# A change to a kernel

A Trainium2 kernel in raw Bass. Each change is traced through the code before it is run; then its result is given, and at the end why.

## The inputs

From the reference program:

~~~python
D_MODEL = 1024
BATCH = 1
SEQ = 512
DEPTH = 2
RMS_EPS = 1e-6
L2_EPS = 1e-6
CHUNK = 64
CONV_K = 4
GDN_HEADS = 4
GDN_DK = 128
GDN_DV = 128
HGRN_HEADS = 4
HGRN_DK = 128
HGRN_DV = 128
RET_HEADS = 4
RET_DK = D_MODEL // RET_HEADS
RET_DV = 2 * RET_DK
ROPE_BASE = 10000.0
N_GROUPS = 4
EXPERTS_PER_GROUP = 4
N_EXPERTS = N_GROUPS * EXPERTS_PER_GROUP
D_EXPERT = 256
TOP_K_INNER = 2
N_EVEN = (DEPTH + 1) // 2
N_ODD = DEPTH // 2
GDN_QK_W = GDN_HEADS * GDN_DK
GDN_V_W = GDN_HEADS * GDN_DV
GDN_CONV_W = 2 * GDN_QK_W + GDN_V_W
HGRN_K_W = HGRN_HEADS * HGRN_DK
HGRN_V_W = HGRN_HEADS * HGRN_DV
EVEN_SPLITS = (GDN_CONV_W, GDN_V_W, GDN_HEADS, GDN_HEADS, HGRN_K_W, HGRN_K_W, HGRN_V_W, HGRN_V_W)
EVEN_IN = sum(EVEN_SPLITS)
EVEN_MIX_W = GDN_V_W + HGRN_V_W
RET_QK_W = RET_HEADS * RET_DK
RET_V_W = RET_HEADS * RET_DV
ODD_SPLITS = (RET_QK_W, RET_QK_W, RET_V_W, RET_V_W)
ODD_IN = sum(ODD_SPLITS)
ODD_MIX_W = RET_V_W
kernel_name = 'hybrid_gdn_hgrn2_retnet_hmoe'
def setup_inputs(seed: int = 0) -> dict:
    key = jax.random.key(seed)
    ks = jax.random.split(key, 24)
    f32 = jnp.float32
    def normal(k, shape, scale):
        return scale * jax.random.normal(k, shape, f32)
    def gain(k, shape):
        return 1.0 + 0.02 * jax.random.normal(k, shape, f32)
    dt = jnp.exp(jax.random.uniform(ks[6], (N_EVEN, GDN_HEADS), f32, math.log(1e-3), math.log(1e-1)))
    return {
        'x': normal(ks[0], (BATCH, SEQ, D_MODEL), 1.0),
        'norm_mix_w': gain(ks[1], (DEPTH, D_MODEL)),
        'norm_ffn_w': gain(ks[2], (DEPTH, D_MODEL)),
        'even_w_in': normal(ks[3], (N_EVEN, D_MODEL, EVEN_IN), D_MODEL ** -0.5),
        'gdn_conv_w': normal(ks[4], (N_EVEN, CONV_K, GDN_CONV_W), CONV_K ** -0.5),
        'gdn_a_log': jnp.log(jax.random.uniform(ks[5], (N_EVEN, GDN_HEADS), f32, 1.0, 16.0)),
        'gdn_dt_bias': dt + jnp.log(-jnp.expm1(-dt)),
        'gdn_norm_w': gain(ks[7], (N_EVEN, GDN_DV)),
        'hgrn_lb_logits': normal(ks[8], (DEPTH + 1, HGRN_K_W), 0.1),
        'hgrn_norm_w': gain(ks[9], (N_EVEN, HGRN_DV)),
        'even_w_out': normal(ks[10], (N_EVEN, EVEN_MIX_W, D_MODEL), EVEN_MIX_W ** -0.5),
        'odd_w_in': normal(ks[11], (N_ODD, D_MODEL, ODD_IN), D_MODEL ** -0.5),
        'ret_norm_w': gain(ks[12], (N_ODD, RET_DV)),
        'odd_w_out': normal(ks[13], (N_ODD, ODD_MIX_W, D_MODEL), ODD_MIX_W ** -0.5),
        'router_c_w': normal(ks[14], (DEPTH, D_MODEL, N_GROUPS), D_MODEL ** -0.5),
        'router_c_b': normal(ks[15], (DEPTH, N_GROUPS), 0.01),
        'router_f_w': normal(ks[16], (DEPTH, D_MODEL, N_EXPERTS), D_MODEL ** -0.5),
        'router_f_b': normal(ks[17], (DEPTH, N_EXPERTS), 0.01),
        'moe_w_gate_up': normal(ks[18], (DEPTH, N_EXPERTS, D_MODEL, 2 * D_EXPERT), D_MODEL ** -0.5),
        'moe_w_down': normal(ks[19], (DEPTH, N_EXPERTS, D_EXPERT, D_MODEL), D_EXPERT ** -0.5),
        'final_norm_w': gain(ks[20], (D_MODEL,)),
    }
def setup_inputs(seed=0):
    import zlib
    import numpy as np
    out = dict(_drawn_inputs(seed))
    spreads = {}
    factors = {'hgrn_lb_logits': 8.0,
     'ret_norm_w': 4.38,
     'router_c_b': 4.778,
     'router_f_b': 4.415,
     'final_norm_w': 2.957}
    for name, (base, spread) in spreads.items():
        noise = np.random.default_rng([zlib.crc32(name.encode()), seed]).standard_normal(out[name].shape)
        drawn = base * np.exp(spread * noise) if base else spread * noise
        out[name] = jnp.asarray(drawn.astype(out[name].dtype))
    for name, factor in factors.items():
        out[name] = (out[name] * factor).astype(out[name].dtype)
    return out
~~~

## The kernel

This version passes the check below. Parts that the changes do not touch are left out, as marked.

~~~python
from contextlib import ExitStack
import concourse.bass as bass
from concourse import mybir
import numpy as np
F32 = mybir.dt.float32
F32R = mybir.dt.float32r
I32 = mybir.dt.int32
I8 = mybir.dt.int8
BF16 = mybir.dt.bfloat16
U32 = mybir.dt.uint32
ALU = mybir.AluOpType
ACT = mybir.ActivationFunctionType
AX = mybir.AxisListType
P = 128
SEQ = 512
DM = 1024
# ... lines 17 to 24 left out
NE = 16
NG = 4
EPG = 4
FE = 256
# ... lines 29 to 33 left out
SLOT_TILES = NE + 7
EMPTY = 4096.0
LEVELS = (1, 2, 4, 8, 16, 32)
DVE_LO = range(26, 36)
EVEN_COL = {"q": 0, "k": 512, "v": 1024, "z": 1536, "hq": 2056, "hf": 2568, "hi": 3080, "hg": 3592}
BLOCKS = [("even_in", n, EVEN_COL[n]) for n in ("q", "k", "v", "hf", "hi", "hq", "z", "hg")]
# ... lines 40 to 47 left out
MOE_PIECE = (4 * 10, 4 * 26 + 6 * NE)
NPIECE = 4 * len(BLOCKS) + 12 * NE
def first_piece(db):
    return 4 * db + (6 * NE if db >= MOE_AT[0] else 0)
# ... lines 52 to 54 left out
def splits_at(step):
# ... lines 56 to 58 left out
    if k == "part" and step[1] == 7:
        if step[3][0] == 0:
            return [first_piece(7) + 3] if step[2] == 0 else []
        return [first_piece(8) + step[2]]
    if k == "piece" or k == "part" and step[3][0] == 0:
        return [first_piece(step[1]) + step[2] + 3]
    return []
def dve_splits_at(step):
    k = step[0]
    if k == "part" and step[1] == 7:
        at = splits_at(step) if step[3][0] > 0 else {0: [first_piece(7) + 2], 1: [first_piece(7) + 3]}.get(step[2], [])
    elif k == "piece" or k == "part" and step[3][0] == 0:
        at = [first_piece(step[1]) + step[2] + 2]
    else:
        at = []
    return [i for i in at if i in DVE_LO]
def raw_slot(i):
    for m in MOE_PIECE:
# ... lines 77 to 88 left out
def rot_index(db):
    return [b for b, (_, w, _) in enumerate(BLOCKS) if isinstance(w, tuple) and w[0] in ("rq", "rk")].index(db)
def rotary(i):
    if any(m <= i < m + 6 * NE for m in MOE_PIECE):
        return False
    which = BLOCKS[i // 4 if i < MOE_PIECE[0] else (i - 6 * NE) // 4][1]
    return isinstance(which, tuple) and which[0] in ("rq", "rk")
def evac_engine(db):
    kind, which, _ = BLOCKS[db]
    return "dve" if kind.endswith("out") or isinstance(which, tuple) and which[0] != "rg" else "act"
def evac_count(db, t):
    return 4 * sum(evac_engine(b) == evac_engine(db) for b in range(db)) + t + 1
# ... lines 101 to 107 stand in the diff
    return {0: (0,), 1: (1, 2), 3: (3, 4), 5: (5, 6)}.get(c, ())
def schedule():
# ... lines 110 to 115 left out
    def part(db, kp, *ts):
        return ("part", db, kp, ts)
# ... lines 118 to 238 left out
def build(nc, a, out):
    ctx = ExitStack()
    with ctx:
        def sb(name, shape, dt=F32):
            return ctx.enter_context(nc.sbuf_tensor(name, shape, dt))
        def sem(name):
# ... lines 245 to 251 stand in the diff
        X = sb("x", [P, NT, DM])
        with nc.sbuf_tensor("overflow_x", [P, DM], F32) as over_xt:
            pass
        HTH = sb("hT_hi", [P, KD, SEQ], F32R)
        with nc.sbuf_tensor("overflow_y", [P, DM], F32) as over_yt:
            pass
        HTL = sb("hT_lo", [P, KD, SEQ], F32R)
# ... lines 259 to 268 left out
        S = sb("state", [P, 512])
# ... lines 270 to 274 left out
        ar = sb("arena", [P, 22528])
        idx = sb("slot_rows", [P, 2, SLOT_TILES], I32)
        cur = sb("cur_rows", [P, 4], U32)
        eid = sb("overflow_expert", [1, 8], I32)
        ps = ctx.enter_context(nc.psum_tensor("ps", [P, 8, 512], F32))
        def reg(off, n):
            return ar[:, off:off + n]
        def rounded(off, n):
            return ar_r[:, off:off + n]
        def v3(ap, k):
            return ap.rearrange("p (k n) -> p k n", k=k)
# ... lines 286 to 345 left out
        def rq_half(hh, c, low):
            return v3(rounded(0, 8192), 4)[:, 2 * c + low, DM + 512 * hh:DM + 512 * hh + 512]
# ... lines 348 to 351 left out
        def rat_half(J, low):
            return rounded(16384 + 1280 * low + (0, 512, 896, 1152)[J], SEQ - P * J)
# ... lines 354 to 374 left out
        def fin(T):
            return reg(DM * T, DM)
        zeros = reg(14336, 256).bitcast(BF16)
        hTf = v3(reg(0, 4096), 8)
        xg = v3(reg(7168, 2048), 2)
        ysb = v3(reg(9216, 2048), 2)
# ... lines 381 to 388 stand in the diff
        def squares(n):
            return reg(11264 if n else 7168, DM)
# ... lines 391 to 393 left out
        def s_(name):
            if name not in SEM:
                SEM[name] = sem(name)
            return SEM[name]
# ... lines 398 to 416 left out
        def in_turn(n, it):
            return n + 12 * (it if isinstance(it, int) else 2)
        def raw_loaded_at(n, it):
            if isinstance(it, int):
                return 16 * raw_load(in_turn(n, it))
            return it * 16 + 16 * (raw_load(in_turn(n, it)) - 2)
        def piece_src(i):
            for l in range(2):
                if MOE_PIECE[l] <= i < MOE_PIECE[l] + 6 * NE:
                    q = i - MOE_PIECE[l]
# ... lines 427 to 433 left out
            kind, which, c = BLOCKS[db]
# ... lines 435 to 448 left out
        def wait_lo(eng, i):
            eng.wait_ge(lo_dve if lo_by_dve(i) else lo_pool, lo_count(i))
# ... lines 451 to 518 left out
        RO = 12288
# ... lines 520 to 538 left out
        slots_u, slotA, slotB = (reg(RO + n, 8).bitcast(U32) for n in (1190, 1198, 2554))
# ... lines 540 to 558 left out
        w_early, w_slot, token_at = small[:, 420:428], small[:, 428:430], v3(small[:, 430:438], 2)
# ... lines 560 to 564 left out
        def overflow_sp(sp, l):
            n = overflow_flag(sp, l)
            with sp.If(n > 0):
                with sp.Fori(0, 7) as j:
                    sp.wait_ge(s_(f"ov_stored{l}"), j + 1)
# ... lines 570 to 573 left out
                    sp.dma_start(ovWg.rearrange("p k c -> p (k c)"), wg).then_inc(s_(f"ov_w{l}"), 16)
                    sp.dma_start(ovWd, wd).then_inc(s_(f"ov_w{l}"), 16)
# ... lines 576 to 580 left out
        def _(sp):
            def load_x(T):
                sp.dma_start(X[:, T, :], a["x"][0].rearrange("(T p) d -> T p d", p=P)[T]).then_inc(s_(f"x_loaded{T}"), 16)
            def load(i):
                before = raw_before(i)
                if before is not None:
                    wait_lo(sp, before)
                for l, m in enumerate(MOE_PIECE):
                    if i == m + NRAW:
                        sp.wait_ge(dense_ready, 4 * (MOE_AT[l] - 1))
                    if i == m + NRAW_MOE:
                        for q in range(2):
                            sp.wait_ge(s_(f"xg_loaded{q}"), 128 * l + 16)
                sp.dma_start(raw_at(i), piece_src(i)).then_inc(raw_loaded[RAW_SLOTS[i]], 16)
            load_x(0)
            sp.dma_start(ident[:, :], a["c_ident"]).then_inc(s_("ident_loaded"), 16)
# ... lines 597 to 607 left out
            with nc.allow_non_contiguous_dma(reason="one value of a head's norm weight per partition"):
                for dst, src in small_ones:
                    sp.dma_start(dst, src).then_inc(s_("consts_loaded"), 16)
            def moe_loads(l):
                m = MOE_PIECE[l]
                for i in range(m, m + 28):
                    load(i)
                with sp.Fori(2, NE // 2 - 1) as it:
                    for j in range(12):
                        n = m + 4 + j
                        sp.wait_ge(lo_dve, it * 12 + (lo_count(n) - 12))
                        sp.dma_start(raw_at(in_turn(n, it)), moe_src(l, it * 2, j // 6, j % 6))\
                            .then_inc(raw_loaded[RAW_SLOTS[in_turn(n, it)]], 16)
                for i in range(m + 88, m + 6 * NE):
                    load(i)
# ... lines 623 to 630 stand in the diff
                for T in range(1, NT):
                    sp.dma_start(YP[T], src[T]).then_inc(s_(f"yp_loaded{T}"), 16)
            for i in range(3, MOE_PIECE[0]):
                load(i)
            moe_loads(0)
            after = MOE_PIECE[0] + 6 * NE
# ... lines 637 to 639 left out
            overflow_sp(sp, 0)
            for i in range(after + 4, MOE_PIECE[1]):
                load(i)
            moe_loads(1)
            for i in range(MOE_PIECE[1] + 6 * NE, NPIECE):
                load(i)
            load_early_rows(1)
            overflow_sp(sp, 1)
            rows_out = out[0].rearrange("(T p) d -> T p d", p=P)
            for T in range(3):
                sp.wait_ge(s_("fin_dve"), T + 1)
                sp.dma_start(rows_out[T], fin(T)).then_inc(s_("out_stored"), 16)
            for hf in range(2):
                c = slice(512 * hf, 512 * hf + 512)
                sp.wait_ge(s_("fin_dve"), 4 + hf)
                sp.dma_start(rows_out[3][:, c], fin(3)[:, c]).then_inc(s_("out_stored"), 16)
            sp.wait_ge(s_("out_stored"), 16 * (NT + 1))
        @block.gpsimd
        def _(pool):
            L = Line(pool, "pool")
            def lo(i):
                if i >= NPIECE or lo_by_dve(i):
                    return
                pool.wait_ge(hi_done, i + 1)
                wait_spl_free(pool, i)
                pool.tensor_tensor(columns_of(i, wl[:, i % NSPL, :, :]), raw_columns(i), columns_of(i, wh[:, i % NSPL, :, :]).bitcast(F32),
                                   ALU.subtract).then_inc(lo_pool, 1)
            def first_lo(n):
                if n == 0:
                    for i in range(3):
                        lo(i)
# ... lines 671 to 679 left out
            def moe(l):
                m = MOE_PIECE[l]
                last_row = pool.to_reg(SEQ - 1)
                last_pair_row = pool.to_reg(2 * SEQ - 1)
# ... lines 684 to 687 left out
                def gather(par):
                    pool.indirect_dma_start(out=xg[:, par, :], out_offset=None, in_=hs_dram[l],
                                            in_offset=bass.IndirectOffsetOnAxis(ap=idx[:, 0, par:par + 1].bitcast(U32), axis=0),
                                            bounds_check=last_row, oob_is_err=False).then_inc(s_(f"xg_loaded{par}"), 16)
# ... lines 692 to 694 left out
                def gather_ahead(it, par):
                    pool.wait_ge(s_("xT_ready"), it * 4 + (32 * l + 2 * par + 2))
                    col = it * 2 + (2 + par)
                    col = slice(col, col + 1) if isinstance(col, int) else bass.ds(col, 1)
                    pool.tensor_copy(cur[:, par:par + 1], idx[:, 0, col].bitcast(U32)).then_inc(G, 1)
                def gather_now(it, par):
                    pool.indirect_dma_start(out=xg[:, par, :], out_offset=None, in_=hs_dram[l],
                                            in_offset=bass.IndirectOffsetOnAxis(ap=cur[:, par:par + 1], axis=0),
                                            bounds_check=last_row, oob_is_err=False).then_inc(s_(f"xg_loaded{par}"), 16)
                def scatter(it, par, g):
                    col = it * 2 + par
                    col = slice(col, col + 1) if isinstance(col, int) else bass.ds(col, 1)
                    pool.tensor_copy(cur[:, 2 + par:3 + par], idx[:, 1, col].bitcast(U32)).then_inc(G, 1)
# ... lines 708 to 710 left out
                    pool.indirect_dma_start(out=y2_dram[l], out_offset=bass.IndirectOffsetOnAxis(ap=cur[:, 2 + par:3 + par], axis=0),
                                            in_=ysb[:, par, :], in_offset=None,
                                            bounds_check=last_pair_row, oob_is_err=False).then_inc(s_(f"y_stored{par}"), 16)
# ... lines 714 to 720 left out
                def two_experts(it):
                    for par in range(2):
                        gather_ahead(it + 1, par)
                        pool.wait_ge(G, it * 4 + (28 * l + 2 * par + 3))
# ... lines 725 to 731 stand in the diff
                    for e in range(2):
                        rows = idx[:, 1, LAST + e:LAST + e + 1].bitcast(U32)
# ... lines 734 to 747 stand in the diff
                    free_last(NE // 2 - 2, par)
                free_last(NE // 2 - 1, 0)
                n = overflow_flag(pool, l)
                with pool.If(n > 0):
# ... lines 752 to 759 left out
                    with pool.Fori(0, 7) as j:
                        pool.tensor_copy(cur[:, 0:1], idx[:, 0, bass.ds(j + NE, 1)].bitcast(U32)).then_inc(s_(f"ov_cur{l}"), 1)
# ... lines 762 to 764 left out
                        pool.indirect_dma_start(out=over_x, out_offset=None, in_=hs_dram[l],
                                                in_offset=bass.IndirectOffsetOnAxis(ap=cur[:, 0:1], axis=0),
# ... lines 767 to 773 stand in the diff
                                                bounds_check=last_pair_row, oob_is_err=False).then_inc(s_(f"ov_ydma{l}"), 16)
                        pool.wait_ge(s_(f"ov_ydma{l}"), j * 16 + 16)
                        pool.nop().then_inc(s_(f"ov_stored{l}"), 1)
                for i in range(4):
                    lo(m + 6 * NE + i)
# ... lines 779 to 787 left out
            for step in SCHEDULE:
                if step[0] in ("piece", "part", "rows"):
                    for i in splits_at(step):
                        lo(i)
# ... lines 792 to 795 left out
                elif step[0] == "outnorm":
                    lo(first_piece(step[2]) + 5)
# ... lines 798 to 810 left out
                elif step[0] == "evac" and BLOCKS[step[1]][1] and isinstance(BLOCKS[step[1]][1], tuple) and BLOCKS[step[1]][1][0] == "rg":
# ... lines 812 to 817 left out
        def _(act):
            A = Line(act, "act")
            dense_reads = [0]
            def hi(i):
# ... lines 822 to 825 left out
                act.activation(columns_of(i, wh[:, i % NSPL, :, :]), raw_columns(i), ACT.Copy).then_inc(hi_done, 1)
# ... lines 827 to 902 left out
            def load_wb(n):
# ... lines 904 to 906 left out
                act.dma_start(wb(n), NORM_W[n].rearrange("(a n) -> a n", a=1).broadcast_to([P, DM])).then_inc(s_("wb_loaded"), 16)
# ... lines 908 to 982 left out
            def evac(db, ts_=tuple(range(4))):
                kind, which, _c = BLOCKS[db]
# ... lines 985 to 1055 left out
            def moe(l):
                m = MOE_PIECE[l]
# ... lines 1058 to 1061 left out
                A(act.activation(small[:, 414:415], onec, ACT.Silu))
                used = s_("moe_used")
                def silu(E, par, count):
                    act.wait_ge(used, count)
                    act.activation(sg[:, par, :], ps[:, par, 0:FE], ACT.Silu).then_inc(s_("silu_done"), 1)
# ... lines 1067 to 1073 left out
                def expert(it, par):
                    E = it * 2 + (16 * l + par)
                    b = m + 4 + 6 * par
                    last = isinstance(it, int) and it == NE // 2 - 1
                    def hi_in(j):
# ... lines 1079 to 1081 left out
                        act.activation(wh[:, n % NSPL, :, :], raw_at(in_turn(n, it)), ACT.Copy).then_inc(hi_done, 1)
                    act.wait_ge(s_("aT_ready"), E + 1)
                    act.activation(HTH[:, 4 + par, 0:256], ps[:, 6, 0:256], ACT.Copy).then_inc(s_("aT_hi"), 1)
                    n0 = 0
                    if not last or par == 0:
# ... lines 1087 to 1090 left out
                        if not last:
                            xT_hi(l, it * 2 + (par + 2), par)
                        hi_in(7)
                    if last and par == 1:
                        hi(m + 6 * NE)
# ... lines 1096 to 1102 stand in the diff
                        if last:
                            act.activation(late_hi[:, par, c], ps[:, 2 + hf, :], ACT.Copy, scale=w_slot[:, par:par + 1]).then_inc(s_("y_read"), 1)
                            continue
                        act.activation(ysb[:, par, c], ps[:, 2 + hf, :], ACT.Copy).then_inc(s_("y_read"), 1)
                        if hf == 0:
                            hi_in(8)
# ... lines 1109 to 1115 stand in the diff
                    for par in range(2):
                        expert(it, par)
# ... lines 1118 to 1121 left out
                n = overflow_flag(act, l)
                with act.If(n > 0):
# ... lines 1124 to 1137 stand in the diff
                        act.dma_start(YP[T], src[T]).then_inc(s_(f"ov_w{l}"), 16)
            def xT_hi(l, e, par):
                for g in range(2):
                    act.wait_ge(s_("xT_ready"), e * 2 + (32 * l + g + 1))
                    act.activation(HTH[:, 2 * par + g, :], ps[:, 4 + g, :], ACT.Copy).then_inc(s_("xT_hi"), 1)
            act.dma_start(wb(0), NORM_W[0].rearrange("(a n) -> a n", a=1).broadcast_to([P, DM])).then_inc(s_("wb0_loaded"), 16)
# ... lines 1144 to 1146 left out
            for step in SCHEDULE:
# ... lines 1148 to 1160 left out
                elif k in ("piece", "part", "rows"):
# ... lines 1162 to 1199 left out
                elif k == "evac":
                    if step[1] in (8, 24):
# ... lines 1202 to 1204 left out
                        for dst, src in ((Lst, a["c_Lst"]), (iotas, a["c_iota"]),
# ... lines 1206 to 1208 left out
                                         (rw[:, :, 4:20], a["router_f_w"][l].rearrange("(k p) c -> p k c", p=P)),
                                         (nw, a["norm_ffn_w"][l].rearrange("(k p) -> p k", p=P)),
# ... lines 1211 to 1218 stand in the diff
                    h = step[1]
                    if h > 0:
# ... lines 1221 to 1224 left out
                elif k == "moe":
                    hi(MOE_PIECE[step[1]] + 3)
                    moe(step[1])
        @block.vector
        def _(dve):
            D = Line(dve, "dve")
# ... lines 1231 to 1236 stand in the diff
                lb3 = vec[:, 48:60]
                D(tt(lbs[:, 0:4], lb3[:, 0:4], lb3[:, 4:8], ALU.max))
# ... lines 1239 to 1245 left out
                D(ts(c1, lbs[:, 8:12], -0.5, 0.5, ALU.mult, ALU.add))
# ... lines 1247 to 1249 left out
            def combine(l, T, j):
                dve.wait_ge(s_("yp_second0" if T == 0 and j == 1 else f"yp_loaded{T}"), 16 * (l + 1))
# ... lines 1252 to 1258 stand in the diff
            def add_late(l, T):
                dve.wait_ge(s_("late_rows"), 4 * l + T + 1)
                b = late_banks(l, T)
                D(tt(v3(X[:, T, :], 2), v3(X[:, T, :], 2), ps[:, b:b + 2, :], ALU.add), s_(f"moe_added{l}"))
            def norm(n):
# ... lines 1264 to 1281 stand in the diff
                            combine(0, T + 1, 1)
                            add_late(0, T + 1)
                        lo_tiles(("hT", n, T), T)
                    return
                if n == 4:
                    def last(T):
# ... lines 1288 to 1290 left out
                    for T in (2, 3):
                        for j in range(2):
                            combine(1, T, j)
                        add_late(1, T)
                        last(T - 2)
                    last(2)
# ... lines 1297 to 1322 left out
            def outnorm(l, db):
                c0 = BLOCKS[db][2]
                def add(T):
                    dve.wait_ge(dense_ready, 4 * db + T + 1)
# ... lines 1327 to 1333 stand in the diff
                D(dve.memset(ones_b, 1.0))
# ... lines 1335 to 1351 left out
                D.read(dve.tensor_copy(hTf[:, 4:8, cols(NT - 1)], v3(tile(name), 4)), name)
                slots(l, 0)
            def lo_tiles(name, T):
                for g in range(2):
                    nm = name + (g,)
                    dve.wait_ge(s_("hT_hi_made"), hT_hi_count(nm))
                    hi, lo = (x[:, 4 * g:4 * g + 4, cols(T)] for x in ((HTH2, HTL2) if name[0:3] == ("yT", 1, 0) else (HTH, HTL)))
                    if name[0:2] == ("hT", 2):
                        for j in range(4):
                            k = 4 * g + j
                            ins = stt(lo[:, j, :], tile(nm)[:, cols(j)], nw1[:, k:k + 1], hi[:, j, :].bitcast(F32), ALU.mult, ALU.subtract)
# ... lines 1363 to 1366 left out
                    elif name[0:2] == ("yT", 0):
                        D.read(stt(lo, v3(tile(nm), 4), head_w[:, g:g + 1], hi.bitcast(F32), ALU.mult, ALU.subtract), nm)
                    else:
                        D.read(tt(lo, v3(tile(nm), 4), hi.bitcast(F32), ALU.subtract), nm)
# ... lines 1371 to 1494 left out
            def hgrn(step):
# ... lines 1496 to 1502 left out
                elif step[0] == "hlevel":
                    n = step[1]
                    s = LEVELS[n]
                    for pr in range(2):
                        tile_is_ready(dve, ("lv", n, pr))
                        got = tile(("lv", n, pr))[:, 0:256].rearrange("p (x b s) -> p x b s", x=8, s=s)
                        mask = lvmask[:, n, :].rearrange("p (b s) -> p b s", s=s).unsqueeze(1).broadcast_to([P, 8, CH // 2 // s, s])
                        D.read(dve.copy_predicated(halves(pair_of_hat(pr), s)[1], mask, got), ("lv", n, pr))
                        doubled(n + 1, pr)
            def hscan(c):
# ... lines 1513 to 1515 left out
                tile_is_ready(dve, ("hs", c))
# ... lines 1517 to 1524 stand in the diff
            def dense_read_by_act(db, t):
                dve.wait_ge(dense_read["act"], evac_count(db, t))
            def evac(db, ts_=tuple(range(4))):
                kind, which, c0 = BLOCKS[db]
                if which in ("q", "k", "v") :
                    dst = QF if which == "q" else convolved
                    for t in range(4):
# ... lines 1532 to 1535 left out
                        for j in (2, 1):
                            d = 3 - j
                            D(stt(o[:, d:SEQ], c[:, 0:SEQ - d], w[j], o[:, d:SEQ], ALU.mult, ALU.add))
                        D(stt(o[:, 3:SEQ], c[:, 0:SEQ - 3], w[0], o[:, 3:SEQ], ALU.mult, ALU.add), s_("conv_done"))
                elif which == "hf":
                    for t in range(4):
                        dense_read_by_act(db, t)
                        D(ts(HB[:, t, :], HK[:, t, :], c1[:, t:t + 1], c2[:, t:t + 1], ALU.mult, ALU.add))
                        D(ts(HK[:, t, :], HB[:, t, :], -1.0, 1.0, ALU.mult, ALU.add), s_("f_ready"))
# ... lines 1545 to 1551 left out
                elif kind == "odd_in" and which[0] in ("rq", "rk"):
# ... lines 1553 to 1623 left out
            def slots(l, G):
                Ts, n = slice(2 * G, 2 * G + 2), slice(4 * G, 4 * G + 4)
                dve.wait_ge(s_("r_pos"), 2 * l + G + 1)
                at = v3(place_at[:, 0:64], 4)[:, Ts, :]
# ... lines 1628 to 1634 left out
            def route(l):
# ... lines 1636 to 1643 left out
                for G in range(2):
# ... lines 1645 to 1647 left out
                    D(tt(sl8[:, Ts, :, :], oh[:, Ts, :, :], v3(logit[:, G, 8:40], 2).unsqueeze(2).broadcast_to([P, 2, 2, NE]), ALU.mult))
                D(dve.tensor_reduce(top, sl8, AX.X, ALU.add))
                D(tt(ed, top[:, :, 1], top[:, :, 0], ALU.subtract), s_("r_eexp"))
            def slot_rows(found, c, on):
                D(dve.tensor_reduce(rowf[:, c], v3(found, 2).rearrange("p j n -> p n j"), AX.X, ALU.add))
                D(dve.tensor_copy(idx[:, 1, c], rowf[:, c]))
                D(ts(idx[:, 0, c], idx[:, 1, c], 1, None, ALU.logical_shift_right), on)
            def overflow_slots(l):
                at = v3(place_at[:, 0:64], 4)
                D(stt(ovt, ovx[:, 0:NE], 128.0, past16, ALU.mult, ALU.add))
                D(stt(over, at, 128.0, bc_m(ovt), ALU.is_ge, ALU.mult))
                D(tt(slotv, at, bc_m(offs16), ALU.add))
                D(tt(slotv, slotv, over, ALU.add))
                D(tt(sl8, oh, slotv.unsqueeze(2).broadcast_to([P, 4, 2, NE]), ALU.mult))
                D(dve.tensor_reduce(slotf, sl8.rearrange("p T j e -> p (T j) e"), AX.X, ALU.add))
                D(dve.tensor_copy(slots_u, slotf))
            def overflow_hot():
                n7 = SLOT_TILES - NE
                D(ts(slotB, slots_u, P - 1, None, ALU.bitwise_and))
                D(ts(slotA, slots_u, 7, None, ALU.logical_shift_right))
                D(tt(hitA, iotaA[:, NE:SLOT_TILES].unsqueeze(1).broadcast_to([P, 8, n7]), slotA.unsqueeze(2).broadcast_to([P, 8, n7]), ALU.is_equal))
                D(tt(hotO.rearrange("p n (j e) -> p n j e", j=2), hitA.unsqueeze(2).broadcast_to([P, 8, 2, n7]),
                     tokv.rearrange("p (j n) -> p n j", j=2).unsqueeze(3).broadcast_to([P, 8, 2, n7]), ALU.mult))
                for n in (0, 4):
                    D(tt(hotB[:, n:n + 4, :], iotaB.unsqueeze(1).broadcast_to([P, 4, P]),
                         slotB[:, n:n + 4].unsqueeze(2).broadcast_to([P, 4, P]), ALU.is_equal), s_("r_hot"))
            def overflow_rows(l):
                dve.wait_ge(s_("r_rows"), 2 * l + 2)
                slot_rows(over_at, slice(NE, SLOT_TILES), None)
                D(tt(v3(cmp7, 7), bc_m(ovx[:, 1:NE + 1], 7), iota8[:, 0:7].unsqueeze(2).broadcast_to([P, 7, 16]), ALU.is_le))
                D(dve.tensor_reduce(eidf[:, 0:7], v3(cmp7, 7), AX.X, ALU.add))
                D(ts(eidf[:, 0:7], eidf[:, 0:7], float(NE - 1), None, ALU.min))
                D(dve.tensor_copy(eidf[:, 7:8], ovx[:, NE:NE + 1]))
                D(dve.tensor_copy(eid[:, :], eidf[0:1, :]), s_("slots_known"))
            def pair_weights(l):
                dve.wait_ge(s_("r_exp"), 2 * l + 2)
                D(dve.tensor_reduce(gp, r_a, AX.X, ALU.add))
                D(ts(mx, ed, 1.0, None, ALU.add))
                D(tt(gp, gp, mx, ALU.mult))
# ... lines 1687 to 1699 stand in the diff
            def xT_lo(l, e, par):
                for g in range(2):
                    dve.wait_ge(s_("xT_hi"), e * 2 + (32 * l + g + 1))
                    tt(HTL[:, 2 * par + g, :], ps[:, 4 + g, :], HTH[:, 2 * par + g, :].bitcast(F32), ALU.subtract).then_inc(s_("xT_lo"), 1)
            def moe(l):
                m = MOE_PIECE[l]
# ... lines 1706 to 1710 left out
                def gated(E, par):
                    dve.wait_ge(s_("silu_done"), E + 1)
                    tt(aact[:, par, :], sg[:, par, :], ps[:, par, FE:2 * FE], ALU.mult).then_inc(s_("act_done"), 1)
# ... lines 1714 to 1725 left out
                def expert(it, par):
                    E = it * 2 + (16 * l + par)
                    b = m + 4 + 6 * par
                    last = isinstance(it, int) and it == NE // 2 - 1
# ... lines 1730 to 1732 left out
                    if not last or par == 0:
# ... lines 1734 to 1736 left out
                        if not last:
                            xT_lo(l, it * 2 + (par + 2), par)
                        lo_in(b + 7, it)
                        if not last:
# ... lines 1741 to 1750 stand in the diff
                for par in range(2):
                    expert(NE // 2 - 1, par)
# ... lines 1753 to 1759 stand in the diff
            dve.memset(onec, 1.0).then_inc(s_("zeros_set"), 1)
            for sm, n in ((s_("act_done"), 2), (s_("xT_lo"), 2), (s_("aT_lo"), 1), (lo_dve, 4)):
# ... lines 1762 to 1830 left out
        def _(pe):
# ... lines 1832 to 1862 left out
            def late_rows(l, T):
                if T == 0:
                    pe.wait_ge(s_("slot_token_made"), 2 * (l + 1))
# ... lines 1866 to 2001 left out
            def hT_ready(db, t=NT - 1):
                last = {0: ("hT", 0), 8: ("yT", 0, 0), 10: ("hT", 2), 22: ("yT", 1, 0), 24: ("yT", 1, 1)}.get(db)
                if last:
                    tile_is_read(pe, last + (t, 1))
            def rows(db, t, kps=(0, 1, 2, 3)):
# ... lines 2007 to 2021 left out
            def piece(db, kp, part=tuple(range(NT))):
# ... lines 2023 to 2026 left out
                kind, which, _c = BLOCKS[db]
# ... lines 2028 to 2032 left out
                for t in part:
# ... lines 2034 to 2036 left out
                    for k2 in range(2):
                        k = 2 * kp + k2
                        first, last = kp == 0 and k2 == 0, kp == 3 and k2 == 1
# ... lines 2040 to 2283 left out
            def moe(l):
# ... lines 2285 to 2317 left out
                slots_to_rows(over_at, hotO, empty[:, 2 * NE - SLOT_TILES:SLOT_TILES], 4 * l + 2).then_inc(s_("r_rows"), 1)
                def expert(it, par):
                    E = it * 2 + (16 * l + par)
                    b = m + 4 + 6 * par
                    last = isinstance(it, int)
# ... lines 2323 to 2328 left out
                    if not last or par == 0:
# ... lines 2330 to 2333 left out
                        if not last:
                            xT(l, it * 2 + (par + 2), par, it * 16 + (base + 16))
                    pe.wait_ge(s_("aT_lo"), E + 2)
                    for hf in range(2):
                        sl = split_ready(b + n0 + hf, it)
                        pe.wait_ge(s_("y_read"), E * 2 + (hf + 1))
                        if last and par == 1:
# ... lines 2341 to 2345 left out
                with pe.Fori(0, NE // 2 - 1) as it:
# ... lines 2347 to 2351 left out
                with pe.If(n > 0):
                    pe.wait_ge(s_("xT_lo"), 32 * (l + 1) + 2)
                    with pe.Fori(0, 7) as j:
                        pe.wait_ge(s_(f"ov_x{l}"), j * 16 + 16)
                        pe.wait_ge(s_(f"ov_w{l}"), j * 32 + 32)
                        for g in range(2):
# ... lines 2358 to 2364 stand in the diff
                        pe.wait_ge(s_(f"ov_act{l}"), j + 1)
# ... lines 2366 to 2376 stand in the diff
            for step in SCHEDULE:
# ... lines 2378 to 2397 left out
                elif k == "rows":
                    if step[1] != MOE_AT[0]:
                        rows(*step[1:])
# ... lines 2401 to 2494 left out
~~~

## The check

Each version is built for the chip and then run in the instruction-level simulator with its race detector on. The run must end, and the outputs must be finite and agree with the reference within bounds. A version can fail by a data race, a semaphore race, a deadlock, NaN or inf, wrong values, a read of memory that it has not written, or a refusal by the build. The simulator fills memory that was never written with NaN and refuses most reads of bytes that still belong to an earlier tile.

## Change 1, to the kernel above

~~~diff
--- before.py
+++ after.py
@@ -101,7 +101,7 @@
 def h_count(n, T):
     return sum((NT, NT - 1, 0, NT - 1)[m] for m in range(n)) + T + 1
 def lo_by_dve(i):
-    return i in DVE_LO or any(m + 2 <= i < m + 6 * NE for m in MOE_PIECE) or first_piece(10) + 2 <= i < first_piece(10) + 4
+    return i in DVE_LO or any(m + 2 <= i < m + 6 * NE for m in MOE_PIECE)
 def lo_count(i):
     return sum(lo_by_dve(j) == lo_by_dve(i) for j in range(i + 1)) + 4 * lo_by_dve(i)
 def states_of(c):
@@ -245,7 +245,7 @@
             return ctx.enter_context(nc.semaphore(name))
         hs_dram = [nc.dram_tensor(f"hs{l}", (SEQ, DM), F32, kind="Internal").ap() for l in range(2)]
         w_dram = [nc.dram_tensor(f"w{l}", (2 * SEQ, 1), F32, kind="Internal").ap() for l in range(2)]
-        y2_dram = [nc.dram_tensor(f"y2{l}", (2 * SEQ, DM), F32, kind="Internal").ap() for l in range(2)]
+        y2_dram = [nc.dram_tensor("y2", (2 * SEQ, DM), F32, kind="Internal").ap()] * 2
         raw = sb("raw", [P, NRAW, 2, 512])
         wh = sb("wh", [P, NSPL, 2, 512], F32R)
         wl = sb("wl", [P, NSPL, 2, 512], F32R)
@@ -381,8 +381,8 @@
         sg = v3(reg(11264, 512), 2)
         aact = v3(reg(11776, 512), 2)
         LAST = NE - 2
-        YP = [reg(at, 2048).rearrange("p (j d) -> p j d", j=2) for at in (12288, 14336, 2048, 4096)]
-        no_rows = reg(15360, 1024)
+        YP = [reg(at, 2048).rearrange("p (j d) -> p j d", j=2) for at in (0, 2048, 4096, 14336)]
+        no_rows = reg(21760, 512)
         late_hi, late_lo = v3(rounded(9216, 2048), 2), v3(rounded(7168, 2048), 2)
         over_x, over_y = over_xt[:, :], over_yt[:, :]
         slot_token = [tokens[:, 512 * e:512 * e + 512] for e in range(2)]
@@ -623,8 +623,6 @@
             def load_early_rows(l):
                 for q in range(2):
                     sp.wait_ge(s_(f"y_stored{q}"), 112 * (l + 1))
-                sp.wait_ge(s_("late_ready"), 64 * (l + 1))
-                sp.wait_ge(s_("slot_token_made"), 2 * (l + 1))
                 src = y2_dram[l].rearrange("(T p j) d -> T p j d", p=P, j=2)
                 sp.dma_start(YP[0][:, 0, :], src[0][:, 0, :]).then_inc(s_("yp_loaded0"), 16)
                 sp.dma_start(YP[0][:, 1, :], src[0][:, 1, :]).then_inc(s_("yp_second0"), 16)
@@ -725,7 +723,7 @@
                         carry()
                         gather_now(it, par)
                         scatter(it, par, it * 4 + (28 * l + 2 * par + 4))
-                        if par == 1 or not isinstance(it, int):
+                        if par == 1 or not isinstance(it, int) or it > 0:
                             free_last(it, par)
                 def late_experts():
                     pool.wait_ge(s_("w_stored"), 16 * (l + 1))
@@ -734,14 +732,10 @@
                         pool.indirect_dma_start(out=w_slot[:, e:e + 1], out_offset=None, in_=w_dram[l],
                                                 in_offset=bass.IndirectOffsetOnAxis(ap=rows, axis=0),
                                                 bounds_check=last_pair_row, oob_is_err=False).then_inc(s_("late_ready"), 16)
-                    for e in range(2):
-                        rows = idx[:, 1, LAST + e:LAST + e + 1].bitcast(U32)
-                        pool.indirect_dma_start(out=y2_dram[l], out_offset=bass.IndirectOffsetOnAxis(ap=rows, axis=0),
-                                                in_=no_rows, in_offset=None,
-                                                bounds_check=last_pair_row, oob_is_err=False).then_inc(s_("late_ready"), 16)
                 two_experts(0)
+                two_experts(1)
                 late_experts()
-                with pool.Fori(1, NE // 2 - 2) as it:
+                with pool.Fori(2, NE // 2 - 2) as it:
                     two_experts(it)
                 for par in range(2):
                     scatter(NE // 2 - 2, par, 28 * l + 27 + par)
@@ -767,7 +761,7 @@
                                                 bounds_check=last_row, oob_is_err=False).then_inc(s_(f"ov_x{l}"), 16)
                         pool.tensor_copy(cur[:, 2:3], idx[:, 1, bass.ds(j + NE, 1)].bitcast(U32)).then_inc(s_(f"ov_cur{l}"), 1)
                         pool.wait_ge(s_(f"ov_cur{l}"), j * 2 + 2)
-                        pool.wait_ge(s_(f"ov_y{l}"), j * 2 + 2)
+                        pool.wait_ge(s_(f"ov_by_act{l}"), j * 6 + 6)
                         carry()
                         pool.indirect_dma_start(out=y2_dram[l], out_offset=bass.IndirectOffsetOnAxis(ap=cur[:, 2:3], axis=0),
                                                 in_=over_y, in_offset=None,
@@ -1096,7 +1090,7 @@
                         hi(m + 6 * NE + 1)
                     act.wait_ge(s_("ysb_free"), E + 1)
                     if last:
-                        act.wait_ge(s_("late_ready"), 64 * (l + 1))
+                        act.wait_ge(s_("late_ready"), 32 * (l + 1))
                     for hf in range(2):
                         c = slice(512 * hf, 512 * hf + 512)
                         act.wait_ge(used, it * 12 + (6 * NE * l + 6 * par + 4 + n0 + hf + 1))
@@ -1109,7 +1103,7 @@
                 for n in range(4):
                     expert(*divmod(n, 2))
                     if n == 1:
-                        act.wait_ge(s_("slot_token_made"), 2 * (l + 1))
+                        act.wait_ge(s_("w_ready"), l + 1)
                         with nc.allow_non_contiguous_dma(reason="two weights of a token"):
                             act.dma_start(w_dram[l].rearrange("(T p j) o -> p T (j o)", p=P, j=2), v3(w12, 4)).then_inc(s_("w_stored"), 16)
                 with act.Fori(2, NE // 2 - 1) as it:
@@ -1124,14 +1118,14 @@
                     with act.Fori(0, 7) as j:
                         for g in range(2):
                             act.wait_ge(s_(f"ov_by_pe{l}"), j * 6 + (g + 1))
-                            act.activation(hTf[:, 4 * g:4 * g + 4, 0:P], v3(ps[:, 4 + g, :], 4), ACT.Copy).then_inc(s_(f"ov_xTr{l}"), 1)
+                            act.activation(hTf[:, 4 * g:4 * g + 4, 0:P], v3(ps[:, 4 + g, :], 4), ACT.Copy).then_inc(s_(f"ov_by_act{l}"), 1)
                         act.wait_ge(s_(f"ov_by_pe{l}"), j * 6 + 3)
-                        act.activation(sg[:, 0, :], ps[:, 0, 0:FE], ACT.Silu).then_inc(s_(f"ov_silu{l}"), 1)
+                        act.activation(sg[:, 0, :], ps[:, 0, 0:FE], ACT.Silu).then_inc(s_(f"ov_by_act{l}"), 1)
                         act.wait_ge(s_(f"ov_by_pe{l}"), j * 6 + 4)
-                        act.activation(hTf[:, 0:2, P:2 * P], ps[:, 6, 0:256].rearrange("p (k n) -> p k n", k=2), ACT.Copy).then_inc(s_(f"ov_aTr{l}"), 1)
+                        act.activation(hTf[:, 0:2, P:2 * P], ps[:, 6, 0:256].rearrange("p (k n) -> p k n", k=2), ACT.Copy).then_inc(s_(f"ov_by_act{l}"), 1)
                         for hf in range(2):
                             act.wait_ge(s_(f"ov_by_pe{l}"), j * 6 + (hf + 5))
-                            act.activation(over_y[:, 512 * hf:512 * hf + 512], ps[:, (1, 7)[hf], :], ACT.Copy).then_inc(s_(f"ov_y{l}"), 1)
+                            act.activation(over_y[:, 512 * hf:512 * hf + 512], ps[:, (1, 7)[hf], :], ACT.Copy).then_inc(s_(f"ov_by_act{l}"), 1)
                     act.wait_ge(s_(f"ov_stored{l}"), SLOT_TILES - NE + 1)
                     src = y2_dram[l].rearrange("(T p j) d -> T p j d", p=P, j=2)
                     for T in range(NT):
@@ -1211,8 +1205,14 @@
                                          (tokv, a["c_tok"]), (beaten_by, a["c_beat"])):
                             with nc.allow_non_contiguous_dma(reason="one value of a norm weight per partition and block"):
                                 act.dma_start(dst, src).then_inc(s_("router_loaded"), 16)
+                    if step[1] == 4:
+                        act.wait_ge(s_("y_cleared"), 16)
                     if not BLOCKS[step[1]][0].endswith("out"):
                         evac(step[1])
+                    if step[1] == 1:
+                        act.wait_ge(s_("no_rows_set"), 1)
+                        act.dma_start(y2_dram[0].rearrange("(p n) (k c) -> p (n k) c", p=P, c=512), no_rows.unsqueeze(1).broadcast_to([P, 16, 512]))\
+                            .then_inc(s_("y_cleared"), 16)
                 elif k == "yT":
                     yT(*step[1:])
                 elif k == "score":
@@ -1231,6 +1231,7 @@
             tt, ts, stt = dve.tensor_tensor, dve.tensor_scalar, dve.scalar_tensor_tensor
             def consts():
                 D(dve.memset(S[:, :], 0.0))
+                D(dve.memset(no_rows, 0.0), s_("no_rows_set"))
                 tile_is_ready(dve, "vec")
                 D.read(dve.tensor_copy(vec[:, :], tile("vec")[:, 0:60]), "vec")
                 D(dve.tensor_copy(lvmask[:, :, :], lv_raw))
@@ -1252,7 +1253,7 @@
                 D(stt(X[:, T, :], YP[T][:, j, :], w_early[:, 2 * T + j:2 * T + j + 1], X[:, T, :], ALU.mult, ALU.add))
             def late_low(l, e, hf):
                 c = slice(512 * hf, 512 * hf + 512)
-                dve.wait_ge(s_("late_ready"), 64 * (l + 1))
+                dve.wait_ge(s_("late_ready"), 32 * (l + 1))
                 dve.wait_ge(s_("y_read"), 32 * l + 31 + 2 * e + hf)
                 stt(late_lo[:, e, c], ps[:, 2 + hf, :], w_slot[:, e:e + 1], late_hi[:, e, c].bitcast(F32), ALU.mult, ALU.subtract)\
                     .then_inc(s_("late_low_made"), 1)
@@ -1264,18 +1265,16 @@
                 if n in (2, 4):
                     l = n // 2 - 1
                     combine(l, 0, 0)
-                    combine(l, 0, 1)
                     late_low(l, 1, 0)
                     late_low(l, 1, 1)
+                    combine(l, 0, 1)
+                    add_late(l, 0)
                     combine(l, 1, 0)
-                    add_late(l, 0)
                     combine(l, 1, 1)
                     add_late(l, 1)
                 if n == 2:
                     dve.wait_ge(s_("wb_loaded"), 32)
                     lo_tiles(("hT", n, 0), 0)
-                    for i in range(4):
-                        lo(first_piece(10) + i)
                     for T in range(1, NT):
                         if T + 1 < NT:
                             combine(0, T + 1, 0)
@@ -1327,7 +1326,6 @@
                     x = X[:, T, c0:c0 + 512]
                     D(tt(x, x, ps[:, T, :], ALU.add), dense_read["dve"])
                 dve.wait_ge(s_("router_loaded"), 144 * (l + 1))
-                D(dve.memset(no_rows, 0.0))
                 D(dve.memset(ar[:, 7168:9216], 0.0), s_("xg_cleared"))
                 D(tt(rw, rw, nw.unsqueeze(2).broadcast_to([P, KD, 20]), ALU.mult), s_("norm_w_applied"))
                 D(dve.tensor_copy(Lst_b, Lst))
@@ -1517,8 +1515,6 @@
                 tile_is_ready(dve, ("ho", c))
                 D.read(tt(S[:, :], Stmp[:, :], tile(("hs", c)), ALU.add), ("hs", c))
             def lo(i):
-                if not lo_by_dve(i):
-                    return
                 dve.wait_ge(hi_done, i + 1)
                 wait_spl_free(dve, i)
                 tt(wl[:, i % NSPL, :, :], raw_at(i), wh[:, i % NSPL, :, :].bitcast(F32), ALU.subtract).then_inc(lo_dve, 1)
@@ -1687,13 +1683,13 @@
                 w = v3(w12, 4)
                 D(dve.reciprocal(w[:, :, 0], gp))
                 D(tt(w[:, :, 1], w[:, :, 0], ed, ALU.mult))
-                D(dve.memset(w_slot, 0.0))
+                D(dve.memset(w_slot, 0.0), s_("w_ready"))
+            def slot_tokens():
                 D(ts(slotB, slotA, 1, None, ALU.logical_shift_right))
                 D(ts(w_early, slotB, LAST // 2, None, ALU.not_equal))
                 D(tt(w_early, w_early, w12, ALU.mult))
                 D(tt(token_at, idx[:, 0, LAST:NE].unsqueeze(2).broadcast_to([P, 2, NT]),
                      offs16[:, 0:NT].unsqueeze(1).broadcast_to([P, 2, NT]), ALU.subtract))
-            def slot_tokens():
                 for e in range(2):
                     D(tt(v3(slot_token[e], NT), iotaB.unsqueeze(1).broadcast_to([P, NT, P]),
                          token_at[:, e, :].unsqueeze(2).broadcast_to([P, NT, P]), ALU.is_equal), s_("slot_token_made"))
@@ -1741,10 +1737,10 @@
                             lo_in(b + 8, it)
                     if last:
                         late_low(l, 0, par)
+                    if last and par == 1:
+                        slot_tokens()
                 for n in range(4):
                     expert(*divmod(n, 2))
-                    if n == 0:
-                        slot_tokens()
                 with dve.Fori(2, NE // 2 - 1) as it:
                     for par in range(2):
                         expert(it, par)
@@ -1753,7 +1749,7 @@
                 n = overflow_flag(dve, l)
                 with dve.If(n > 0):
                     with dve.Fori(0, 7) as j:
-                        dve.wait_ge(s_(f"ov_silu{l}"), j + 1)
+                        dve.wait_ge(s_(f"ov_by_act{l}"), j * 6 + 3)
                         tt(aact[:, 0, :], sg[:, 0, :], ps[:, 0, FE:2 * FE], ALU.mult).then_inc(s_(f"ov_act{l}"), 1)
                     dve.wait_ge(s_(f"ov_w{l}"), 32 * (SLOT_TILES - NE) + 16 * NT)
             dve.memset(zeros, 0.0).then_inc(s_("zeros_set"), 1)
@@ -2358,7 +2354,7 @@
                             for q in range(4):
                                 ins = tr(ps[:, 4 + g, cols(q)], over_x[:, 4 * g + q:DM:KD], ident[:, :])
                             ins.then_inc(s_(f"ov_by_pe{l}"), 1)
-                        pe.wait_ge(s_(f"ov_xTr{l}"), j * 2 + 2)
+                        pe.wait_ge(s_(f"ov_by_act{l}"), j * 6 + 2)
                         for k in range(KD):
                             ins = mm(ps[:, 0, :], hTf[:, k, 0:P], ovWg[:, k, :], start=k == 0, stop=k == KD - 1)
                         ins.then_inc(s_(f"ov_by_pe{l}"), 1)
@@ -2366,11 +2362,12 @@
                         for k in range(2):
                             ins = tr(ps[:, 6, cols(k)], aact[:, 0, cols(k)], ident[:, :])
                         ins.then_inc(s_(f"ov_by_pe{l}"), 1)
-                        pe.wait_ge(s_(f"ov_aTr{l}"), j + 1)
+                        pe.wait_ge(s_(f"ov_by_act{l}"), j * 6 + 4)
                         for hf in range(2):
                             for k in range(2):
                                 ins = mm(ps[:, (1, 7)[hf], :], hTf[:, k, P:2 * P], ovWd[:, k, 512 * hf:512 * hf + 512], start=k == 0, stop=k == 1)
                             ins.then_inc(s_(f"ov_by_pe{l}"), 1)
+                    pe.wait_ge(s_(f"ov_by_act{l}"), 6 * (SLOT_TILES - NE))
             pe.wait_ge(s_("zeros_set"), 2)
             stay_warm(14)
             pe.wait_ge(s_("ident_loaded"), 16)
~~~

### Trace

1. The diff, hunk by hunk.
- `lo_by_dve` drops two pieces of block 10.
- `y2_dram` becomes one DRAM tensor listed twice.
- `YP` moves to arena words 0, 2048, 4096 and 14336; `no_rows` moves to 21760 with 512 words.
- `load_early_rows` loses its waits on `late_ready` and `slot_token_made`.
- Pool: `two_experts(1)` is unrolled, `late_experts` comes later and loses its zero scatter, and `free_last` gains `it > 0`.
- The overflow path merges `ov_xTr`, `ov_silu`, `ov_aTr` and `ov_y` into `ov_by_act`; PE gets a closing wait.
- `late_ready` targets fall from 64 to 32 per layer.
- `w_stored` is now gated by `w_ready`.
- ACT clears `y2` at evac 1 and waits `y_cleared` at evac 4; `no_rows` is set in `consts`.
- DVE: `norm` is reordered, the four `lo` calls go, and the guard in `lo` goes.
- `slot_tokens` takes over the early-weight lines and moves from after expert 0 to the end of the last expert.

2. Splits of block 10. `first_piece(10)` is 40 + 96 = 136. Is anyone left to split 138 and 139? Pool runs `for i in range(4): lo(m + 6 * NE + i)`, with m = 40, which covers 136 to 139, and `lo_by_dve` is now false for all four. `wait_lo` and `lo_count` use the same predicate. The loop in `norm` that served them on DVE is gone, and `dve_splits_at` filters by `DVE_LO`. The printed lines split each piece once.

3. The shared `y2`. Do rows without an early scatter get read unwritten? The clear views `(p n) (k c) -> p (n k) c` with n = 8, k = 2, c = 512, so [128, 16, 512], and the source is broadcast to the same shape, all 1024 rows. It follows `no_rows_set`, and ACT waits `y_cleared` at 16 before evac 4, far ahead of the first scatter. In layer 1 the late rows hold finite layer-0 values, and `w_early` is 0 for the late experts, so they add nothing. Layer-0 reads of `y2` finish before `combine`, on which layer 1 depends. Whether the arena at 21760 is otherwise in use between `consts` and evac 4 rests on lines left out.

4. `late_ready`. Two gathers of 16 per layer remain, so 32(l+1) means both have landed, in ACT's wait and in `late_low`. A full multiple of 16 per DMA is what the Trainium skill's DMA page requires for landed data. `w_slot` is zeroed before `w_ready`; ACT waits that before storing `w_dram`, and Pool waits `w_stored` before gathering. The chain closes.

5. Merged overflow semaphore. Per trip ACT increments six times in order: two copies, silu, aT, two y halves. Trip 0: PE waits 2, DVE 3, PE 4, Pool 6. Trip 3: 20, 21, 22, 24. Trip 6: 38, 39, 40, 42, and PE's last wait is 6 · 7 = 42. All increments come from one engine, so each value has one meaning.

6. Unrolled `two_experts(1)`. For it = 1 both parities reach `free_last`, as they did in the dynamic loop, where `not isinstance(it, int)` was true. For it = 0 only par 1 does, as before. The scatter counts per parity stay: trips 0 to 5 plus the closing `scatter(NE // 2 - 2, par, ...)`, seven in all, 112 increments. The layer totals agree with `112 * (l + 1)`.

7. New places of `YP` against the router scratch. `RO = 12288`, and `slots_u, slotA, slotB = (reg(RO + n, 8)...) for n in (1190, 1198, 2554)`. So slotA is words 13486 to 13493 and slotB is 14842 to 14849. `YP[3]` is `reg(14336, 2048)`, words 14336 to 16383. slotB lies wholly inside `YP[3]`. The old `YP[1]` held the same range, and there the SP wait on `slot_token_made` at 2(l+1) stood ahead of the load.

8. Is slotB still live when `YP[3]` is loaded? `slot_tokens` now starts with `D(ts(slotB, slotA, 1, None, ALU.logical_shift_right))`, a write, followed by `D(ts(w_early, slotB, LAST // 2, None, ALU.not_equal))`, a read. It runs under `if last and par == 1`, at the end of expert (7, 1), on DVE.

9. What orders the load? Layer 1 on SP: after `moe_loads(1)` the range from `MOE_PIECE[1] + 6 * NE` to NPIECE follows, then `load_early_rows(1)`. It waits only `y_stored{q}` at 224 for q = 0 and 1, then issues YP[0] and, with no wait, `for T in range(1, NT)`: YP[1], YP[2], YP[3]. `y_stored` reaches that target when the scatters of trip 6 land. Nothing there depends on expert (7, 1) or on `slot_tokens`.

10. Could a reverse order hold, DVE waiting for the load? Before `slot_tokens` DVE passes `late_low(l, 0, 1)`, which waits `late_ready` and `y_read` at 32l + 32, ACT's reading of expert 14. The visible body of `slot_tokens` has no wait on `yp_loaded3`; that wait is in `combine(l, 3, j)` later. Could a hidden wait of the last expert supply it? `yp_loaded3` is waited for by nothing printed before `norm`, and a DVE-to-SP edge is absent since `slot_token_made` was struck from `load_early_rows`.

11. Timing by hand. Scatter (6, 1) lands, SP issues YP[0] to YP[3] within the DMA latency of about 2 µs each that the Trainium skill gives, while PE and ACT still work through experts 14 and 15 and DVE comes to `slot_tokens`. The DMA write of 14336 to 16383 and the DVE write and read at 14842 to 14849 are unordered both ways. If the load lands first, DVE overwrites eight words of a gathered row; if it lands between the two DVE instructions, `w_early` is computed from row data.

12. Other new overlap: YP[0] and YP[1] cover `hTf`, words 0 to 4095, which the overflow path writes. That path runs only for a positive overflow count, unknown here, so it ranks below.

13. Weighing. Steps 2 to 6 close. The fault of steps 7 to 11 lies on the ordinary path in both layers: the load of `YP[3]` and the slotB accesses of `slot_tokens` share bytes with no semaphore between them. The race detector should report it before any comparison of values, so the forecast is a data race.

Verdict before the run: it fails with a data race (chance of passing: 5 in 100).

### Result

The version failed with a data race.

~~~text
RaceCondition: Single-core race (core 0)
WRITE(arena) without proper synchronization with prior op READ(arena) which is DVE instruction #529, but this WRITE is only synchronized with DVE instructions through #521. The current op is SDMA packets on HWDGE queue of SP (qSPDynamicHW) engines 0,1,2,3,4,5,6,7,8,9,10,11,12,13,14,15 (#158 on engine 0).
Prior Instruction I-4924 : DVE TensorScalarPtr wait:S[dve_line]>=160 out=[dt.float32@small_set+420:[[440, 128], [1, 8]]] in=[dt.uint32@arena_set+14842:[[22528, 128], [1, 8]], 7] op0=AluOpType.not_equal reverse0=False op1=AluOpType.bypass reverse1=False apply_transpose=False is_tensor_scalar_addr=False is_scalar_tensor_tensor=False is_tensor_tensor_scan=False negate_second_output=False  update:S[dve_line]++1
Current Instruction I-328 :  SP DMACopy out=[dt.float32@arena_set+14336:[[22528, 128], [1, 2048]]] in=[dt.float32@y2_set+786432:[[2048, 128], [1, 2048]]] queue=qSPDynamicHW mode=Copy oob_is_err=True cce_op=AluOpType.bypass single_packet=False ant_dge_precooked=True  update:S[yp_loaded3]+=16
~~~

## Trying a fix

Steps 7 to 11 found it: the SP load I-328 writes arena 14336 to 16383, YP[3], while DVE #529 reads slotB at 14842 in slot_tokens; SP is ordered only through DVE #521. Only the YP[3] load needs the struck slot_token_made wait, so the other loads stay early.

~~~diff
--- before.py
+++ after.py
@@ -628,4 +628,6 @@
                 sp.dma_start(YP[0][:, 1, :], src[0][:, 1, :]).then_inc(s_("yp_second0"), 16)
                 for T in range(1, NT):
+                    if T == NT - 1:
+                        sp.wait_ge(s_("slot_token_made"), 2 * (l + 1))
                     sp.dma_start(YP[T], src[T]).then_inc(s_(f"yp_loaded{T}"), 16)
             for i in range(3, MOE_PIECE[0]):
~~~

Each layer raises slot_token_made twice, after every slotB access in the DVE chain, so 2 * (l + 1) orders the YP[3] load behind them. The new risk is a deadlock, if `slot_token_made` depends on a load that SP issues after this wait; the loads of pieces 136 and 137, which ACT's last expert splits, are likely issued before it in lines left out. A second race, in the overflow path or in left-out scratch of the arena, could have been hidden. The odds still favour a pass. Chance of passing: 74 in 100.

The patched version passed the check.

The run confirms that restoring the `slot_token_made` wait before the `YP[3]` load closes the race, and that no deadlock follows in the simulator; the patched version was not run on a chip. The deadlock forecast had leaned on a guess about left-out loads. The patch cures the fault. It takes back part of the struck waits: this load is again held until DVE has made the slot tokens, now at the end of its part of the last expert. Computing `w_early` in `pair_weights` again is another place to mend, untested.

## Why change 1 failed

A DMA write and the accesses to the same bytes by an engine other than its issuer need an order between them, made by one semaphore or by a chain of them. Before the change, the scratch was computed earlier, and SP waited for DVE ahead of the loads.

The result could be wrong on a chip: the Trainium skill says engines are independent processors and unsynchronized access is a real hazard. DVE may overwrite words 506 to 513 of each partition's loaded T = 3 data, or compute `w_early` from row data (not run).

The trace in hindsight. The forecast was right. Steps 7 to 11 decided it, and they hold. Step 12 overstates: only words 0 to 2047 of `hTf` are newly covered, since the old `YP[2]` already covered 2048 to 4095.

Steps 2 and 3 partly rest on left-out lines (`MOE_AT`, other uses of word 21760), and so does the claim of "both layers" in step 13, since the call for layer 0 is not printed. The patched version leaves the lines of steps 2 and 3 alone and passes, which settles their doubts for the simulator. It does not settle the claim of "both layers", since the message reports one load only. The `hTf` overlap of step 12 is not settled either: the patched version still has it, but whether the overflow path ran is not shown.

To carry over. When a change moves a DMA destination, drops its issuer's wait or moves a compute routine, compare the word range of every scratch operand of the routines that can run beside the DMA with its destination, and where they overlap find the semaphore, the chain or the explicit drain that orders them.
